# A change to a kernel

A Trainium2 kernel in Tile. Each change is traced through the code before it is run; then its result is given, and at the end why.

## The inputs

From the reference program:

~~~python
D_MODEL = 1024
BATCH = 1
SEQ = 1024
DEPTH = 1
SSD_HEADS = 16
SSD_HEAD_DIM = 64
SSD_WIDTH = SSD_HEADS * SSD_HEAD_DIM
SSD_GROUPS = 2
SSD_STATE = 128
CONV_WIDTH = 4
CHUNK = 128
CONV_CH = SSD_WIDTH + 2 * SSD_GROUPS * SSD_STATE
ATT_HEADS = 16
ATT_HEAD_DIM = 64
ATT_WIDTH = ATT_HEADS * ATT_HEAD_DIM
Q_BLOCK = 128
MIX_WIDTH = SSD_WIDTH + ATT_WIDTH
IN_SIZES = (SSD_WIDTH, CONV_CH, SSD_HEADS, ATT_WIDTH, ATT_WIDTH, ATT_WIDTH, ATT_HEADS)
IN_WIDTH = sum(IN_SIZES)
D_FF = 4 * D_MODEL
EPS = 1e-5
kernel_name = "hymba_ssd_fox_sqrelu_block"
_first_inputs = setup_inputs
_narrow_inputs = setup_inputs
~~~

The reference program's inputs, by name, type and shape:

~~~text
x: float32 [1, 1024, 1024]
norm_mix_w: float32 [1, 1024]
w_in: float32 [1, 1024, 5664]
conv_w: float32 [1, 4, 1536]
conv_b: float32 [1, 1536]
dt_bias: float32 [1, 16]
a_log: float32 [1, 16]
d_skip: float32 [1, 16]
ssd_norm_w: float32 [1, 1024]
f_bias: float32 [1, 16]
w_out: float32 [1, 2048, 1024]
norm_mlp_w: float32 [1, 1024]
w_up: float32 [1, 1024, 4096]
w_down: float32 [1, 4096, 1024]
norm_final_w: float32 [1024]
~~~

## The kernel

This version passes the check below. Parts that the changes do not touch are left out, as marked.

~~~python
# ... lines 1 to 3 stand in the diff
from concourse import mybir
from concourse._compat import with_exitstack
from concourse.masks import make_identity
F32 = mybir.dt.float32
F32R = mybir.dt.float32r
BF16 = mybir.dt.bfloat16
AF = mybir.ActivationFunctionType
ALU = mybir.AluOpType
AX = mybir.AxisListType
P = 128
T = 1024
D = 1024
NK = D // P
NT = T // P
SSD_W = 1024
NH = 16
HD = 64
GW = 512
GH = 8
COL_Z = 0
COL_X = 1024
COL_B = 2048
COL_C = 2304
COL_DT = 2560
COL_Q = 2576
COL_K = 3600
COL_V = 4624
COL_F = 5648
FF = 4096
NF = FF // P
EPS = 1e-5
NEG = -1e30
@with_exitstack
def tile_hymba_block(
    ctx: ExitStack,
    tc: tile.TileContext,
    x: bass.AP,
    norm_mix_w: bass.AP,
    w_in: bass.AP,
    conv_w: bass.AP,
    conv_b: bass.AP,
    dt_bias: bass.AP,
    a_log: bass.AP,
    d_skip: bass.AP,
    ssd_norm_w: bass.AP,
    f_bias: bass.AP,
    w_out: bass.AP,
    norm_mlp_w: bass.AP,
    w_up: bass.AP,
    w_down: bass.AP,
    norm_final_w: bass.AP,
    out: bass.AP,
):
    nc = tc.nc
    xin = x[0]
    win = w_in[0]
    wout = w_out[0]
# ... lines 61 to 63 left out
    cp = ctx.enter_context(tc.tile_pool(name="cp", bufs=1))
    mp = ctx.enter_context(tc.tile_pool(name="mp", bufs=1))
    sp = ctx.enter_context(tc.tile_pool(name="sp", bufs=2))
    dp = ctx.enter_context(tc.tile_pool(name="dp", bufs=1, space=bass.MemoryType.DRAM))
    pp = ctx.enter_context(tc.tile_pool(name="pp", bufs=1, space=bass.MemoryType.PSUM))
    BUFS = {"hT": 16, "ws": 2, "w": 6, "q": 12, "v": 4, "p": 4, "p0": 4, "t": 6, "y": 2, "vt": 1}
    PBUFS = {"d": 2, "s": 3, "t": 2, "v": 1}
    def sb(tag, shape, dt, name):
        return mp.tile(shape, dt, name=name, tag=tag, bufs=BUFS[tag])
    def small(shape, tag, name, bufs=4):
        return sp.tile(shape, F32, name=name, tag=tag, bufs=bufs)
    def ps(tag, name):
        return pp.tile([P, 512], F32, name=name, tag=tag, bufs=PBUFS[tag])
    def r32(ap):
        return ap.bitcast(F32)
    ident = cp.tile([P, P], F32, name="ident")
    make_identity(nc, ident)
    identb = cp.tile([P, P], BF16, name="identb")
    nc.vector.tensor_copy(identb, ident)
    ones = sb("t", [P, P], F32, "ones")
    nc.vector.memset(ones, 1.0)
    mask01 = cp.tile([P, P], F32, name="mask01")
    nc.gpsimd.affine_select(
        out=mask01, in_=ones, pattern=[[1, P]], compare_op=ALU.is_ge,
        fill=0.0, base=0, channel_multiplier=-1,
# ... lines 89 to 92 left out
    nc.gpsimd.affine_select(
        out=maskf, in_=zero, pattern=[[-1, P]], compare_op=ALU.is_ge,
        fill=NEG, base=0, channel_multiplier=1,
    )
    maskb = cp.tile([P, P], BF16, name="maskb")
# ... lines 98 to 110 left out
    def conv_wt(j, ct):
        return prm[:, j * 12 + ct:j * 12 + ct + 1]
    def conv_bs(ct):
        return prm[:, 48 + ct:49 + ct]
    def mixw(k):
        return prm[:, 60 + k:61 + k]
    def ssdw(k):
        return prm[:, 68 + k:69 + k]
    def mlpw(k):
        return prm[:, 76 + k:77 + k]
    dskip = cp.tile([P, NH], F32, name="dskip")
# ... lines 122 to 140 left out
    def wload(src, name):
        ws = sb("ws", [P, NK, P], F32, f"ws_{name}")
        if not isinstance(src, (list, tuple)):
            src = [(src, 0, P)]
        for s, a, b in src:
            nc.sync.dma_start(out=ws[:, :, a:b], in_=s)
        return ws
    def wsplit(ws, name, th="w", tl="w"):
        wh = sb(th, list(ws.shape), F32R, f"wh_{name}")
        wl = sb(tl, list(ws.shape), F32R, f"wl_{name}")
        nc.gpsimd.tensor_scalar(out=wh, in0=ws, scalar1=1.0, scalar2=1.0, op0=ALU.mult, op1=ALU.mult)
        nc.vector.tensor_tensor(out=wl, in0=ws, in1=r32(wh), op=ALU.subtract)
        return wh, wl
    def wcols(w, c0, n=P):
        return w[:, c0:c0 + n].rearrange("(k p) c -> p k c", p=P)
    def norm_transpose(src_tiles, wt, hh, hl, th, name):
        for k in range(NK):
            pt = ps(("s", "t")[k % 2], f"nt_{name}_{th}_{k}")
# ... lines 159 to 162 left out
            dh = hh[k][:, th * 512:(th + 1) * 512]
            dl = hl[k][:, th * 512:(th + 1) * 512]
# ... lines 165 to 168 left out
    hh = [sb("hT", [P, T], F32R, f"hh{k}") for k in range(NK)]
    hl = [sb("hT", [P, T], F32R, f"hl{k}") for k in range(NK)]
    for th in range(2):
        xs_t = []
        for ti in range(4):
            tt = th * 4 + ti
            xt = sb("q", [P, D], F32, f"x{tt}")
            nc.sync.dma_start(out=xt, in_=xin[tt * P:(tt + 1) * P, :])
            sq = sb("p", [P, D], F32, f"xsq{tt}")
            ss = small([P, 1], "ss1", f"ss_x{tt}")
            nc.scalar.activation(sq, xt, AF.Square, accum_out=ss)
            rs = rstd_of(ss, D, f"x{tt}")
# ... lines 181 to 183 left out
    def proj_T(wh, wl, name, m=P):
        res = []
        for th in range(2):
            pd = ps("d", f"pj_{name}_{th}")
            n = 0
            for k in range(NK):
                for a, b in ((wh, hh), (wh, hl), (wl, hh)):
                    nc.tensor.matmul(
                        pd[:m], a[:, k, :], b[k][:, th * 512:(th + 1) * 512],
                        start=(n == 0), stop=(n == 3 * NK - 1),
                    )
                    n += 1
            res.append(pd)
            yield th, pd
    wdt = sb("p0", [P, NK, 32], F32, "wdt")
    nc.sync.dma_start(out=wdt[:, :, 0:16], in_=wcols(win, COL_DT, 16))
    nc.sync.dma_start(out=wdt[:, :, 16:32], in_=wcols(win, COL_F, 16))
    wdh = sb("p0", [P, NK, 32], F32R, "wdh")
    nc.gpsimd.tensor_scalar(out=wdh, in0=wdt, scalar1=1.0, scalar2=1.0, op0=ALU.mult, op1=ALU.mult)
    wdl = sb("p0", [P, NK, 32], F32R, "wdl")
    nc.vector.tensor_tensor(out=wdl, in0=wdt, in1=r32(wdh), op=ALU.subtract)
    raw_t = sb("q", [32, T], F32, "g_raw")
    for th, pd in proj_T(wdh, wdl, "dtf", 32):
        nc.scalar.copy(raw_t[:, th * 512:(th + 1) * 512], pd[:32])
    def gates():
        g3 = [P, NT, 32]
        pt = ps("t", "g_tr")
# ... lines 211 to 215 left out
        v_t = sb("p0", g3, F32, "g_v")
        nc.vector.tensor_tensor(out=v_t, in0=pt3, in1=row(hbias), op=ALU.add)
        nc.vector.tensor_tensor(out=v_t, in0=v_t, in1=row(hsgn), op=ALU.mult)
        e_t = sb("p0", g3, F32, "g_e")
        nc.vector.scalar_tensor_tensor(out=e_t, in0=v_t, scalar=-1.0, in1=v_t, op0=ALU.mult, op1=ALU.max)
        nc.scalar.activation(e_t, e_t, AF.Exp, scale=-1.0)
        s_t = sb("p0", g3, F32, "g_s")
        nc.vector.tensor_scalar_add(s_t, e_t, 2.0)
        nc.vector.reciprocal(s_t, s_t)
        nc.vector.tensor_tensor(out=s_t, in0=s_t, in1=e_t, op=ALU.mult)
        s2_t = sb("p0", g3, F32, "g_s2")
        nc.vector.tensor_tensor(out=s2_t, in0=s_t, in1=s_t, op=ALU.mult)
        l_t = e_t
        nc.vector.tensor_scalar_mul(l_t, s2_t, 2.0 / 15.0)
        for m in (13, 11, 9, 7, 5, 3):
            nc.vector.scalar_tensor_tensor(
                out=l_t, in0=l_t, scalar=2.0 / m, in1=s2_t, op0=ALU.add, op1=ALU.mult
            )
        nc.vector.scalar_tensor_tensor(out=l_t, in0=l_t, scalar=2.0, in1=s_t, op0=ALU.add, op1=ALU.mult)
        nc.vector.scalar_tensor_tensor(out=s_t, in0=v_t, scalar=0.0, in1=l_t, op0=ALU.max, op1=ALU.add)
        nc.vector.tensor_tensor(out=v_t, in0=s_t, in1=row(hdec), op=ALU.mult)
        sp_t = cp.tile([P, NT, NH], F32, name="g_sp")
        nc.vector.tensor_copy(sp_t, s_t[:, :, 0:NH])
        a_t = sb("q", [32, T], F32, "g_a")
        for hf in range(2):
            pa = ps("t", f"g_at{hf}")
            for c in range(4):
                nc.tensor.transpose(pa[0:32, c * P:(c + 1) * P], v_t[:, hf * 4 + c, :], ident)
            nc.scalar.copy(a_t[:, hf * 512:(hf + 1) * 512], pa[0:32])
        return sp_t, a_t
    sp_t, a_t = gates()
    on_t = sb("q", [32, T], F32, "g_on")
    nc.vector.memset(on_t, 1.0)
    c_t = sb("q", [32, T], F32, "g_c")
    nc.vector.tensor_tensor_scan(
        out=c_t, data0=on_t, data1=a_t, initial=0.0, op0=ALU.mult, op1=ALU.add
    )
    nc.vector.memset(on_t.rearrange("h (c l) -> h c l", l=P)[:, :, 0:1], 0.0)
    cum_t = sb("q", [32, T], F32, "g_cum")
    nc.vector.tensor_tensor_scan(
        out=cum_t, data0=on_t, data1=a_t, initial=0.0, op0=ALU.mult, op1=ALU.add
    )
    cum_d = dp.tile([16, T], F32, name="cum_d")
    nc.sync.dma_start(out=cum_d, in_=cum_t[0:16])
    cq_d = dp.tile([16, 4, T], F32, name="cq_d")
    ck_d = dp.tile([16, 4, T], F32, name="ck_d")
    c1 = sb("q", [32, T], F32R, "g_c1")
    nc.vector.tensor_copy(c1, c_t)
    c2 = sb("q", [32, T], F32R, "g_c2")
    nc.vector.tensor_tensor(out=c2, in0=c_t, in1=r32(c1), op=ALU.subtract)
    onr = sb("q", [32, T], F32R, "g_onr")
    nc.vector.tensor_scalar(out=onr, in0=c_t, scalar1=0.0, scalar2=1.0, op0=ALU.mult, op1=ALU.add)
    nc.sync.dma_start(out=cq_d[:, 0, :], in_=r32(c1[16:32]))
    nc.sync.dma_start(out=cq_d[:, 1, :], in_=r32(onr[16:32]))
    nc.sync.dma_start(out=cq_d[:, 2, :], in_=r32(c2[16:32]))
    nc.sync.dma_start(out=cq_d[:, 3, :], in_=r32(onr[16:32]))
    n1 = sb("q", [32, T], F32R, "g_n1")
    nc.vector.tensor_scalar_mul(n1, r32(c1), -1.0)
    n2 = sb("q", [32, T], F32R, "g_n2")
    nc.vector.tensor_scalar_mul(n2, r32(c2), -1.0)
    nc.sync.dma_start(out=ck_d[:, 0, :], in_=r32(onr[16:32]))
    nc.sync.dma_start(out=ck_d[:, 1, :], in_=r32(n1[16:32]))
    nc.sync.dma_start(out=ck_d[:, 2, :], in_=r32(onr[16:32]))
    nc.sync.dma_start(out=ck_d[:, 3, :], in_=r32(n2[16:32]))
    ce_d = dp.tile([16, NT], F32, name="ce_d")
    nc.sync.dma_start(
        out=ce_d, in_=cum_t[0:16].rearrange("h (c l) -> h c l", l=P)[:, :, P - 1]
    )
    cdb = cp.tile([P, NH, NT], F32, name="cdb")
    nc.sync.dma_start(
        out=cdb.rearrange("p h c -> p (h c)"),
        in_=ce_d.rearrange("h c -> (h c)").partition_broadcast(P),
    )
    pt = ps("t", "tq_cum")
    for c in range(NT):
        nc.tensor.transpose(pt[:, c * 32:(c + 1) * 32], cum_t[:, c * P:(c + 1) * P], ident[0:32, 0:32])
    tq = {"dt": sp_t}
    for nm in ("cum", "ecum", "dec"):
        tq[nm] = cp.tile([P, NT, NH], F32, name=f"tq_{nm}")
    nc.vector.tensor_copy(tq["cum"], pt[:, 0:256].rearrange("p (c h) -> p c h", h=32)[:, :, 0:NH])
    nc.scalar.activation(tq["ecum"], tq["cum"], AF.Exp)
    nc.vector.tensor_tensor(
        out=tq["dec"], in0=cdb.rearrange("p h c -> p c h"), in1=tq["cum"], op=ALU.subtract
    )
# ... lines 300 to 354 stand in the diff
                    wh, wl = whs[k // 4]
# ... lines 356 to 423 stand in the diff
                else:
                    nc.gpsimd.tensor_tensor(
                        out=nxt.rearrange("p (h d) -> p h d", d=HD),
                        in0=prev.rearrange("p (h d) -> p h d", d=HD),
# ... lines 428 to 622 stand in the diff
        nts = []
        for ti in range(4):
            tt = th * 4 + ti
            nt = sb("p", [P, D], F32, f"hn{tt}")
            ss = small([P, 1], "ss1", f"ss_m{tt}")
            nc.scalar.activation(nt, h1[tt], AF.Square, accum_out=ss)
            rs = rstd_of(ss, D, f"m{tt}")
            nc.vector.tensor_scalar_mul(nt, h1[tt], rs)
            nts.append(nt)
        norm_transpose(nts, mlpw, gh, gl, th, "m")
    wfb = sb("ws", [P, D], F32, "wfb")
    nc.sync.dma_start(out=wfb, in_=norm_final_w.partition_broadcast(P))
    FC = 2
    def mlp_up(c):
        us = []
        for f in range(FC):
            ff = c * FC + f
            ws = wload(wcols(wup, ff * P), f"up{ff}")
            wh, wl = wsplit(ws, f"up{ff}")
            row = []
            for th in range(2):
                pd = ps("d", f"pu{ff}_{th}")
                n = 0
                for k in range(NK):
                    for a, b in ((wh, gh), (wh, gl), (wl, gh)):
                        nc.tensor.matmul(
                            pd, a[:, k, :], b[k][:, th * 512:(th + 1) * 512],
                            start=(n == 0), stop=(n == 3 * NK - 1),
                        )
                        n += 1
                u = sb("t", [P, 512], F32, f"u{ff}_{th}")
                nc.scalar.activation(u, pd, AF.Relu)
                nc.gpsimd.tensor_tensor(out=u, in0=u, in1=u, op=ALU.mult)
                uu = sb("hT" if th == 0 else "p", [P, 2, 512], F32R, f"uu{ff}_{th}")
                nc.scalar.copy(uu[:, 0, :], u)
                nc.vector.tensor_tensor(out=uu[:, 1, :], in0=u, in1=r32(uu[:, 0, :]), op=ALU.subtract)
                row.append(uu)
            us.append(row)
        return us
    def mlp_wd(c):
        wd = []
        for f in range(FC):
            ff = c * FC + f
            ws = sb("ws", [P, D], F32, f"wsd{ff}")
            nc.sync.dma_start(out=ws, in_=wdown[ff * P:(ff + 1) * P, :])
            tg = "w" if c == NCH - 1 else "hT"
            wd.append(wsplit(ws, f"dn{ff}", th=tg, tl=tg))
        return wd
    def mlp_down(c, us, wd):
        for tt in range(NT):
            for dh in range(2):
                pd = ps("s", f"pn{c}_{tt}_{dh}")
                n = 0
                for f in range(FC):
                    a = us[f][tt // 4]
                    wh, wl = wd[f]
                    sl = slice((tt % 4) * P, (tt % 4 + 1) * P)
                    for ui, w in ((0, wh), (0, wl), (1, wh)):
                        nc.tensor.matmul(
                            pd, a[:, ui, sl], w[:, dh * 512:(dh + 1) * 512],
# ... lines 683 to 685 left out
                dst = h1[tt][:, dh * 512:(dh + 1) * 512]
                nc.vector.tensor_tensor(out=dst, in0=dst, in1=pd, op=ALU.add)
    NCH = NF // FC
    us = mlp_up(0)
    for c in range(NCH):
        wd = mlp_wd(c)
        nxt = mlp_up(c + 1) if c + 1 < NCH else None
        mlp_down(c, us, wd)
        us = nxt
    for tt in range(NT):
        ss = small([P, 1], "ss1", f"ss_f{tt}")
        sq = sb("p", [P, D], F32, f"fsq{tt}")
        nc.scalar.activation(sq, h1[tt], AF.Square, accum_out=ss)
        rs = rstd_of(ss, D, f"f{tt}")
        nc.vector.scalar_tensor_tensor(
            out=sq, in0=h1[tt], scalar=rs, in1=wfb, op0=ALU.mult, op1=ALU.mult
# ... lines 702 to 708 left out
def kernel(**inputs):
# ... lines 710 to 716 left out
    for name in _INS:
        a = _np.ascontiguousarray(inputs[name])
        arrays[f"in_{name}_dram"] = a
        args.append(
            nc.dram_tensor(f"in_{name}_dram", a.shape, _mybir.dt.from_np(a.dtype), kind="ExternalInput").ap()
        )
    for i, (shape, dtype) in enumerate(_OUTS):
        dt = _mybir.dt.from_np(_np.dtype(dtype))
        args.append(nc.dram_tensor(f"out_{i}_dram", shape, dt, kind="ExternalOutput").ap())
# ... lines 726 to 730 left out
~~~

## The check

Each version is built for the chip and then run in the instruction-level simulator with its race detector on. The run must end, and the outputs must be finite and agree with the reference within bounds. A version can fail by a data race, a semaphore race, a deadlock, NaN or inf, wrong values, a read of memory that it has not written, or a refusal by the build. The simulator fills memory that was never written with NaN and refuses most reads of bytes that still belong to an earlier tile. Tile gives a tile its slot at its first write; tiles of one tag take their slots in the order in which the code first writes them, while other ready work may be reordered; a deadlock over slots is found when the kernel is built.

## Change 1, to the kernel above

~~~diff
--- before.py
+++ after.py
@@ -1,3 +1,4 @@
+from collections import deque
 from contextlib import ExitStack
 import concourse.bass as bass
 import concourse.tile as tile
@@ -300,55 +301,127 @@
     nc.scalar.activation(tq["dec"], tq["dec"], AF.Exp)
     nc.scalar.activation(cdb, cdb, AF.Exp)
     yT_d = dp.tile([2 * SSD_W, T], F32, name="yT_d")
-    def xbc_tile(ct, name, tag="q"):
-        ws = wload(wcols(win, COL_X + ct * P), name)
-        wh, wl = wsplit(ws, name)
-        raw = sb("p", [P, T], F32, f"raw_{name}")
-        for th, pd in proj_T(wh, wl, name):
-            nc.scalar.copy(raw[:, th * 512:(th + 1) * 512], pd)
-        acc = sb("p", [P, T], F32, f"acc_{name}")
-        nc.gpsimd.tensor_scalar(
-            out=acc, in0=raw, scalar1=conv_wt(3, ct), scalar2=conv_bs(ct), op0=ALU.mult, op1=ALU.add
-        )
-        for s in (1, 2, 3):
-            nc.vector.scalar_tensor_tensor(
-                out=acc[:, s:], in0=raw[:, :T - s], scalar=conv_wt(3 - s, ct), in1=acc[:, s:],
-                op0=ALU.mult, op1=ALU.add,
+    pin = [False]
+    def mm(out, lhsT, rhs, start=True, stop=True):
+        i = nc.tensor.matmul(out, lhsT, rhs, start=start, stop=stop)
+        if pin[0]:
+            tc.keep_in_program_order(i)
+    def tr(out, in_, idn):
+        i = nc.tensor.transpose(out, in_, idn)
+        if pin[0]:
+            tc.keep_in_program_order(i)
+    queue = deque()
+    cur = [None]
+    def push(prep, body):
+        queue.append([prep, body, None, False])
+    def prepare(job):
+        if not job[3]:
+            job[2] = job[0]() if job[0] else None
+            job[3] = True
+    def fill(n):
+        while n > 0:
+            if cur[0] is None:
+                if not queue:
+                    return
+                job = queue.popleft()
+                prepare(job)
+                for nxt in list(queue)[:2]:
+                    prepare(nxt)
+                cur[0] = job[1](job[2])
+            try:
+                next(cur[0])
+                n -= 1
+            except StopIteration:
+                cur[0] = None
+    def drain():
+        fill(1 << 30)
+    def proj_mm(wh, wl, name, done):
+        for th in range(2):
+            pd = ps("d", f"pj_{name}_{th}")
+            n = 0
+            for k in range(NK):
+                for a, b in ((wh, hh), (wh, hl), (wl, hh)):
+                    mm(pd, a[:, k, :], b[k][:, th * 512:(th + 1) * 512], n == 0, n == 3 * NK - 1)
+                    n += 1
+                    if n < 3 * NK:
+                        yield
+            done(th, pd)
+            yield
+    def prep_cols(src, name):
+        return lambda: wsplit(wload(src, name), name)
+    def xbc_job(ct, name, res):
+        def body(w):
+            raw = sb("p", [P, T], F32, f"raw_{name}")
+            def done(th, pd):
+                nc.scalar.copy(raw[:, th * 512:(th + 1) * 512], pd)
+            yield from proj_mm(*w, name, done)
+            acc = sb("p", [P, T], F32, f"acc_{name}")
+            nc.gpsimd.tensor_scalar(
+                out=acc, in0=raw, scalar1=conv_wt(3, ct), scalar2=conv_bs(ct), op0=ALU.mult, op1=ALU.add
             )
-        o = sb(tag, [P, T], F32, f"xbc_{name}")
-        nc.scalar.activation(o, acc, AF.Silu)
-        return o
-    def ssd_inputs(g):
-        bT = xbc_tile(8 + g, f"b{g}")
-        cT = xbc_tile(10 + g, f"c{g}")
-        bn = sb("q", [P, NT, P], F32, f"bn{g}")
-        for hf in range(2):
-            pt = ps("t", f"pbn{g}_{hf}")
-            for c in range(4):
-                cc = hf * 4 + c
-                nc.tensor.transpose(pt[:, c * P:(c + 1) * P], bT[:, cc * P:(cc + 1) * P], ident)
-            nc.scalar.copy(bn[:, hf * 4:hf * 4 + 4, :].rearrange("p c n -> p (c n)"), pt)
-        cbm = sb("q", [P, NT, P], F32, f"cbm{g}")
-        for hf in range(2):
-            pc = ps("s", f"pcb{g}_{hf}")
-            for c in range(4):
-                tsl = slice((hf * 4 + c) * P, (hf * 4 + c + 1) * P)
-                nc.tensor.matmul(pc[:, c * P:(c + 1) * P], bT[:, tsl], cT[:, tsl], start=True, stop=True)
-            nc.vector.tensor_tensor(
-                out=cbm[:, hf * 4:hf * 4 + 4, :], in0=pc.rearrange("p (c l) -> p c l", l=P),
-                in1=mask01.unsqueeze(1).to_broadcast([P, 4, P]), op=ALU.mult,
-            )
-        xT = [xbc_tile(4 * g + i, f"x{g}_{i}") for i in range(4)]
-        z = [sb("v", [P, 2, GW], F32, f"z{g}_{i}") for i in range(4)]
-        for cb in range(2):
+            for s in (1, 2, 3):
+                nc.vector.scalar_tensor_tensor(
+                    out=acc[:, s:], in0=raw[:, :T - s], scalar=conv_wt(3 - s, ct), in1=acc[:, s:],
+                    op0=ALU.mult, op1=ALU.add,
+                )
+            o = sb("q", [P, T], F32, f"xbc_{name}")
+            nc.scalar.activation(o, acc, AF.Silu)
+            res[name[:-1] if name[0] != "x" else name[2:]] = o
+        push(prep_cols(wcols(win, COL_X + ct * P), name), body)
+    def bc_job(g, res):
+        def body(_):
+            bT, cT = res["b"], res["c"]
+            bn = sb("q", [P, NT, P], F32, f"bn{g}")
+            for hf in range(2):
+                pt = ps("t", f"pbn{g}_{hf}")
+                for c in range(4):
+                    cc = hf * 4 + c
+                    tr(pt[:, c * P:(c + 1) * P], bT[:, cc * P:(cc + 1) * P], ident)
+                    if c % 2:
+                        yield
+                nc.scalar.copy(bn[:, hf * 4:hf * 4 + 4, :].rearrange("p c n -> p (c n)"), pt)
+            cbm = sb("q", [P, NT, P], F32, f"cbm{g}")
+            for hf in range(2):
+                pc = ps("t", f"pcb{g}_{hf}")
+                for c in range(4):
+                    tsl = slice((hf * 4 + c) * P, (hf * 4 + c + 1) * P)
+                    mm(pc[:, c * P:(c + 1) * P], bT[:, tsl], cT[:, tsl])
+                    yield
+                nc.vector.tensor_tensor(
+                    out=cbm[:, hf * 4:hf * 4 + 4, :], in0=pc.rearrange("p (c l) -> p c l", l=P),
+                    in1=mask01.unsqueeze(1).to_broadcast([P, 4, P]), op=ALU.mult,
+                )
+            res["bn"], res["cbm"] = bn, cbm
+        push(None, body)
+    def xbc_jobs(g):
+        res = {}
+        xbc_start(g, res)
+        xbc_rest(g, res)
+        return res
+    def xbc_start(g, res):
+        xbc_job(8 + g, f"b{g}", res)
+        xbc_job(10 + g, f"c{g}", res)
+        xbc_job(4 * g, f"x{g}0", res)
+        bc_job(g, res)
+        xbc_job(4 * g + 1, f"x{g}1", res)
+    def xbc_rest(g, res):
+        xbc_job(4 * g + 2, f"x{g}2", res)
+        xbc_job(4 * g + 3, f"x{g}3", res)
+    def z_job(g, cb, tts, z):
+        def prep():
             whs = []
             for kh in range(2):
                 c0 = COL_Z + g * GW + cb * 256
                 src = win[kh * 512:(kh + 1) * 512, c0:c0 + 256].rearrange("(k p) c -> p k c", p=P)
-                ws = sb("ws", [P, 4, 256], F32, f"wsz{g}_{cb}_{kh}")
+                nm = f"z{g}_{cb}_{tts[0]}_{kh}"
+                ws = sb("ws", [P, 4, 256], F32, f"ws{nm}")
                 nc.sync.dma_start(out=ws, in_=src)
-                whs.append(wsplit(ws, f"z{g}_{cb}_{kh}"))
-            for tt in range(NT):
+                whs.append(wsplit(ws, nm))
+            return whs
+        def body(whs):
+            for tt in tts:
+                if tt // 2 not in z:
+                    z[tt // 2] = sb("v", [P, 2, GW], F32, f"z{g}_{tt // 2}")
                 pd = ps("d", f"pz{g}_{cb}_{tt}")
                 n = 0
                 for k in range(NK):
@@ -356,68 +429,75 @@
                     lh = hh[k][:, tt * P:(tt + 1) * P]
                     ll = hl[k][:, tt * P:(tt + 1) * P]
                     for a, b in ((lh, wh), (lh, wl), (ll, wh)):
-                        nc.tensor.matmul(
-                            pd[:, :256], a, b[:, k % 4, :], start=(n == 0), stop=(n == 3 * NK - 1)
-                        )
+                        mm(pd[:, :256], a, b[:, k % 4, :], n == 0, n == 3 * NK - 1)
                         n += 1
+                        if n % 2 == 0 and n < 3 * NK:
+                            yield
                 nc.scalar.activation(z[tt // 2][:, tt % 2, cb * 256:(cb + 1) * 256], pd[:, :256], AF.Silu)
-        return cT, cbm, bn, xT, z
-    def ssd_scan(g, cT, cbm, bn, xT, z):
+                yield
+        push(prep, body)
+    def hb3(ap):
+        return ap.unsqueeze(2).to_broadcast([P, GH, HD])
+    def ssd_scan(g, res, z, nfill):
         h0 = g * GH
+        cT, cbm, bn = res["c"], res["cbm"], res["bn"]
+        xT = [res[str(i)] for i in range(4)]
+        eb, xd, py_in = {}, {}, {}
+        def decay(c):
+            e = sb("p", [P, GH, P], F32, f"eb{g}_{c}")
+            nc.sync.dma_start(out=e, in_=cum_d[h0:h0 + GH, c * P:(c + 1) * P].partition_broadcast(P))
+            for h in range(GH):
+                cs = tq["cum"][:, c, h0 + h:h0 + h + 1]
+                nc.vector.tensor_scalar(
+                    out=e[:, h, :], in0=e[:, h, :], scalar1=cs, scalar2=cs, op0=ALU.min, op1=ALU.subtract
+                )
+            nc.scalar.activation(e, e, AF.Exp)
+            nc.gpsimd.tensor_tensor(
+                out=e, in0=e, in1=cbm[:, c, :].unsqueeze(1).to_broadcast([P, GH, P]), op=ALU.mult
+            )
+            eb[c] = e
+        def inputs(c):
+            px = ps("t", f"px{g}_{c}")
+            for i in range(4):
+                tr(px[:, i * P:(i + 1) * P], xT[i][:, c * P:(c + 1) * P], ident)
+            px3 = px.rearrange("p (h d) -> p h d", d=HD)
+            xdt = sb("t", [P, GH, HD], F32, f"xdt{g}_{c}")
+            nc.vector.tensor_tensor(out=xdt, in0=px3, in1=hb3(tq["dt"][:, c, h0:h0 + GH]), op=ALU.mult)
+            dxs = sb("y", [P, GH, HD], F32, f"dxs{g}_{c}")
+            nc.vector.tensor_tensor(out=dxs, in0=px3, in1=hb3(dskip[:, h0:h0 + GH]), op=ALU.mult)
+            xdec = None
+            if c < NT - 1:
+                xdec = sb("t", [P, GH, HD], F32, f"xdec{g}_{c}")
+                nc.gpsimd.tensor_tensor(
+                    out=xdec, in0=xdt, in1=hb3(tq["dec"][:, c, h0:h0 + GH]), op=ALU.mult
+                )
+            xd[c] = xdt, dxs, xdec
+        def put(c):
+            yf = py_in.pop(c)
+            py = ps("v", f"py{g}_{c}")
+            for i in range(4):
+                tr(py[:, i * P:(i + 1) * P], yf[:, i * P:(i + 1) * P], ident)
+            yt = sb("p0", [P, 4, P], F32, f"yt{g}_{c}")
+            nc.scalar.copy(yt.rearrange("p i t -> p (i t)"), py)
+            nc.sync.dma_start(
+                out=yT_d[g * GW:(g + 1) * GW, c * P:(c + 1) * P].rearrange("(i p) t -> p i t", p=P), in_=yt
+            )
+        decay(0)
+        inputs(0)
         prev = None
         for c in range(NT):
             nm = f"{g}_{c}"
             tsl = slice(c * P, (c + 1) * P)
-            eb = sb("p", [P, GH, P], F32, f"eb{nm}")
-            nc.sync.dma_start(out=eb, in_=cum_d[h0:h0 + GH, tsl].partition_broadcast(P))
-            for h in range(GH):
-                cs = tq["cum"][:, c, h0 + h:h0 + h + 1]
-                nc.vector.tensor_scalar(
-                    out=eb[:, h, :], in0=eb[:, h, :], scalar1=cs, scalar2=cs,
-                    op0=ALU.min, op1=ALU.subtract,
-                )
-            nc.scalar.activation(eb, eb, AF.Exp)
-            nc.gpsimd.tensor_tensor(
-                out=eb, in0=eb, in1=cbm[:, c, :].unsqueeze(1).to_broadcast([P, GH, P]), op=ALU.mult
-            )
-            px = ps("t", f"px{nm}")
-            for i in range(4):
-                nc.tensor.transpose(px[:, i * P:(i + 1) * P], xT[i][:, tsl], ident)
-            px3 = px.rearrange("p (h d) -> p h d", d=HD)
-            def hb3(ap):
-                return ap.unsqueeze(2).to_broadcast([P, GH, HD])
-            xdt = sb("t", [P, GH, HD], F32, f"xdt{nm}")
-            nc.vector.tensor_tensor(out=xdt, in0=px3, in1=hb3(tq["dt"][:, c, h0:h0 + GH]), op=ALU.mult)
-            dxs = sb("y", [P, GH, HD], F32, f"dxs{nm}")
-            nc.vector.tensor_tensor(out=dxs, in0=px3, in1=hb3(dskip[:, h0:h0 + GH]), op=ALU.mult)
-            pb = ps("s", f"pb{nm}")
-            for h in range(GH):
-                nc.tensor.matmul(
-                    pb[:, h * HD:(h + 1) * HD], eb[:, h, :], xdt[:, h, :], start=True, stop=True
-                )
-            t1 = dxs
-            if c > 0:
-                po = ps("s", f"po{nm}")
-                nc.tensor.matmul(po, cT[:, tsl], prev, start=True, stop=True)
-                t2 = sb("t", [P, GH, HD], F32, f"yo{nm}")
-                nc.vector.tensor_tensor(
-                    out=t2, in0=po.rearrange("p (h d) -> p h d", d=HD),
-                    in1=hb3(tq["ecum"][:, c, h0:h0 + GH]), op=ALU.mult,
-                )
-                nc.gpsimd.tensor_tensor(out=dxs, in0=dxs, in1=t2, op=ALU.add)
-            y = sb("t", [P, GH, HD], F32, f"y{nm}")
-            yf = y.rearrange("p h d -> p (h d)")
-            nc.vector.tensor_tensor(
-                out=yf, in0=pb, in1=t1.rearrange("p h d -> p (h d)"), op=ALU.add
-            )
-            nc.vector.tensor_tensor(out=yf, in0=yf, in1=z[c // 2][:, c % 2, :], op=ALU.mult)
+            if c + 1 < NT:
+                decay(c + 1)
+            fill(nfill[0])
+            if c + 1 < NT:
+                inputs(c + 1)
+            xdt, dxs, xdec = xd.pop(c)
+            e = eb.pop(c)
             if c < NT - 1:
-                xdec = sb("t", [P, GH, HD], F32, f"xdec{nm}")
-                nc.gpsimd.tensor_tensor(out=xdec, in0=xdt, in1=hb3(tq["dec"][:, c, h0:h0 + GH]), op=ALU.mult)
                 pa = ps("s", f"pa{nm}")
-                nc.tensor.matmul(
-                    pa, bn[:, c, :], xdec.rearrange("p h d -> p (h d)"), start=True, stop=True
-                )
+                mm(pa, bn[:, c, :], xdec.rearrange("p h d -> p (h d)"))
                 nxt = sb("t", [P, GW], F32, f"st{nm}")
                 if c == 0:
                     nc.scalar.copy(nxt, pa)
@@ -428,195 +508,300 @@
                         in1=hb3(cdb[:, h0:h0 + GH, c]), op=ALU.mult,
                     )
                     nc.vector.tensor_tensor(out=nxt, in0=nxt, in1=pa, op=ALU.add)
+            if c > 0:
+                po = ps("s", f"po{nm}")
+                mm(po, cT[:, tsl], prev)
+                t2 = sb("p0", [P, GH, HD], F32, f"yo{nm}")
+                nc.vector.tensor_tensor(
+                    out=t2, in0=po.rearrange("p (h d) -> p h d", d=HD),
+                    in1=hb3(tq["ecum"][:, c, h0:h0 + GH]), op=ALU.mult,
+                )
+                nc.gpsimd.tensor_tensor(out=dxs, in0=dxs, in1=t2, op=ALU.add)
+            fill(nfill[1])
+            pb = ps("s", f"pb{nm}")
+            for h in range(GH):
+                mm(pb[:, h * HD:(h + 1) * HD], e[:, h, :], xdt[:, h, :])
+            if c < NT - 1:
                 prev = nxt
+            yf = sb("p0", [P, GW], F32, f"y{nm}")
+            nc.vector.tensor_tensor(out=yf, in0=pb, in1=dxs.rearrange("p h d -> p (h d)"), op=ALU.add)
+            nc.vector.tensor_tensor(out=yf, in0=yf, in1=z[c // 2][:, c % 2, :], op=ALU.mult)
             ss = small([P, 1], "ss1", f"ss_{nm}")
-            sq = sb("p0", [P, GW], F32, f"ysq{nm}")
-            nc.scalar.activation(sq, yf, AF.Square, accum_out=ss)
+            nc.scalar.activation(e[:, 0:4, :].rearrange("p h l -> p (h l)"), yf, AF.Square, accum_out=ss)
             rs = rstd_of(ss, GW, f"s{nm}")
             nc.scalar.activation(yf, yf, AF.Copy, scale=rs)
-            py = ps("v", f"py{nm}")
-            for i in range(4):
-                nc.tensor.transpose(py[:, i * P:(i + 1) * P], yf[:, i * P:(i + 1) * P], ident)
-            yt = sb("p0", [P, 4, P], F32, f"yt{nm}")
-            nc.scalar.copy(yt.rearrange("p i t -> p (i t)"), py)
-            nc.sync.dma_start(
-                out=yT_d[g * GW:(g + 1) * GW, tsl].rearrange("(i p) t -> p i t", p=P), in_=yt
+            py_in[c] = yf
+            if c > 0:
+                put(c - 1)
+            fill(nfill[2])
+        fill(nfill[0])
+        put(NT - 1)
+    qks, vs = {}, {}
+    def qk_job(h):
+        def body(w):
+            q1 = sb("q", [P, T], F32R, f"q1_{h}")
+            q2 = sb("q", [P, T], F32R, f"q2_{h}")
+            k1 = sb("q", [P, T], F32R, f"k1_{h}")
+            k2 = sb("q", [P, T], F32R, f"k2_{h}")
+            nc.gpsimd.dma_start(out=q2[64:68, :], in_=cq_d[h])
+            nc.gpsimd.dma_start(out=k2[64:68, :], in_=ck_d[h])
+            def done(th, pd):
+                s = slice(th * 512, (th + 1) * 512)
+                nc.scalar.activation(q1[0:64, s], pd[0:64], AF.Copy, scale=0.125)
+                nc.scalar.copy(k1[64:128, s], pd[64:128])
+                nc.vector.scalar_tensor_tensor(
+                    out=q1[64:128, s], in0=pd[0:64], scalar=0.125, in1=r32(q1[0:64, s]),
+                    op0=ALU.mult, op1=ALU.subtract,
+                )
+                nc.vector.tensor_tensor(
+                    out=k2[0:64, s], in0=pd[64:128], in1=r32(k1[64:128, s]), op=ALU.subtract
+                )
+                for o, i in ((q2, q1[0:64]), (k1, k1[64:128])):
+                    nc.gpsimd.tensor_scalar(
+                        out=o[0:64, s], in0=r32(i[:, s]), scalar1=1.0, scalar2=1.0,
+                        op0=ALU.mult, op1=ALU.mult,
+                    )
+            yield from proj_mm(*w, f"qk{h}", done)
+            qks[h] = q1, q2, k1, k2
+        push(
+            prep_cols(
+                [(wcols(win, COL_Q + h * HD, HD), 0, HD), (wcols(win, COL_K + h * HD, HD), HD, P)], f"qk{h}"
+            ),
+            body,
+        )
+    def v_job(pr):
+        def body(w):
+            v2 = [sb("v", [P, NT, P], F32R, f"v{pr}_{a}") for a in range(2)]
+            vts = []
+            def done(hf, pd):
+                vt = sb("vt", [P, 512], F32, f"vt{pr}_{hf}")
+                nc.scalar.copy(vt, pd)
+                vts.append(vt)
+            def turn(hf):
+                pt = ps("d", f"pv{pr}_{hf}")
+                for j in range(4):
+                    tr(pt[:, j * P:(j + 1) * P], vts[hf][:, j * P:(j + 1) * P], ident)
+                p3 = pt.rearrange("p (j e) -> p j e", e=P)
+                for a in range(2):
+                    src = p3[:, :, a * HD:(a + 1) * HD]
+                    dh = v2[a][:, hf * 4:hf * 4 + 4, 0:HD]
+                    dl = v2[a][:, hf * 4:hf * 4 + 4, HD:P]
+                    nc.scalar.copy(dh, src)
+                    nc.vector.tensor_tensor(out=dl, in0=src, in1=r32(dh), op=ALU.subtract)
+            n = 0
+            for _ in proj_mm(*w, f"v{pr}", done):
+                n += 1
+                if n == 36:
+                    turn(0)
+                yield
+            yield
+            yield
+            turn(1)
+            vs[pr] = v2
+        push(prep_cols(wcols(win, COL_V + pr * P), f"v{pr}"), body)
+    scores = {}
+    def s_unit(h, i):
+        q1, q2, k1, k2 = qks[h]
+        nm = f"{h}_{i}"
+        qs = slice(i * P, (i + 1) * P)
+        n = (i + 1) * P
+        pt = sb("p", [P, T], F32, f"p{nm}") if i >= 4 else sb("p0", [P, 512], F32, f"p{nm}")
+        nb = (n + 511) // 512
+        mx = small([P, 2], "mx", f"mx{nm}")
+        sm = small([P, 2], "sm", f"sm{nm}")
+        ss = []
+        for b in range(nb):
+            b0, b1 = b * 512, min(n, b * 512 + 512)
+            w = b1 - b0
+            last = b == nb - 1
+            s = ps("s", f"s{nm}_{b}")
+            mm(s[:, :w], q1[:, qs], k1[:, b0:b1], True, False)
+            mm(s[:, :w], q2[0:68, qs], k2[0:68, b0:b1], False, not last)
+            if last:
+                mm(s[:, w - P:w], identb, maskb, False, True)
+            nc.vector.reduce_max(out=mx[:, b:b + 1], in_=s[:, :w], axis=AX.X)
+            ss.append((s, b0, w))
+        if nb == 1:
+            nc.vector.tensor_scalar_mul(mx[:, 0:1], mx[:, 0:1], -1.0)
+        else:
+            nc.vector.tensor_scalar(
+                out=mx[:, 0:1], in0=mx[:, 0:1], scalar1=mx[:, 1:2], scalar2=-1.0,
+                op0=ALU.max, op1=ALU.mult,
             )
-    def qk_proj(h):
-        ws = wload(
-            [(wcols(win, COL_Q + h * HD, HD), 0, HD), (wcols(win, COL_K + h * HD, HD), HD, P)], f"qk{h}"
+        for b, (s, b0, w) in enumerate(ss):
+            nc.scalar.activation(
+                pt[:, b0:b0 + w], s[:, :w], AF.Exp, bias=mx[:, 0:1], accum_out=sm[:, b:b + 1]
+            )
+        rs = small([P, 1], "rs", f"rs{nm}")
+        if nb == 1:
+            nc.vector.reciprocal(rs, sm[:, 0:1])
+        else:
+            nc.vector.tensor_tensor(out=rs, in0=sm[:, 0:1], in1=sm[:, 1:2], op=ALU.add)
+            nc.vector.reciprocal(rs, rs)
+        nc.gpsimd.tensor_scalar(
+            out=pt[:, :n], in0=pt[:, :n], scalar1=rs, scalar2=1.0, op0=ALU.mult, op1=ALU.mult
         )
-        wh, wl = wsplit(ws, f"qk{h}")
-        q1 = sb("q", [P, T], F32R, f"q1_{h}")
-        q2 = sb("q", [P, T], F32R, f"q2_{h}")
-        k1 = sb("q", [P, T], F32R, f"k1_{h}")
-        k2 = sb("q", [P, T], F32R, f"k2_{h}")
-        nc.gpsimd.dma_start(out=q2[64:68, :], in_=cq_d[h])
-        nc.gpsimd.dma_start(out=k2[64:68, :], in_=ck_d[h])
-        for th, pd in proj_T(wh, wl, f"qk{h}"):
-            s = slice(th * 512, (th + 1) * 512)
-            nc.scalar.activation(q1[0:64, s], pd[0:64], AF.Copy, scale=0.125)
-            nc.scalar.copy(k1[64:128, s], pd[64:128])
-            nc.vector.scalar_tensor_tensor(
-                out=q1[64:128, s], in0=pd[0:64], scalar=0.125, in1=r32(q1[0:64, s]),
-                op0=ALU.mult, op1=ALU.subtract,
-            )
-            nc.vector.tensor_tensor(out=k2[0:64, s], in0=pd[64:128], in1=r32(k1[64:128, s]), op=ALU.subtract)
-        for o, i in ((q2, q1[0:64]), (k1, k1[64:128])):
-            nc.gpsimd.tensor_scalar(
-                out=o[0:64], in0=r32(i), scalar1=1.0, scalar2=1.0, op0=ALU.mult, op1=ALU.mult
-            )
-        return q1, q2, k1, k2
-    def v_proj(pr):
-        ws = wload(wcols(win, COL_V + pr * P), f"v{pr}")
-        wh, wl = wsplit(ws, f"v{pr}")
-        vs = [sb("v", [P, NT, P], F32R, f"v{pr}_{a}") for a in range(2)]
-        for hf, pd in proj_T(wh, wl, f"v{pr}"):
-            vt = sb("vt", [P, 512], F32, f"vt{pr}_{hf}")
-            nc.scalar.copy(vt, pd)
-            pt = ps("d", f"pv{pr}_{hf}")
-            for j in range(4):
-                nc.tensor.transpose(pt[:, j * P:(j + 1) * P], vt[:, j * P:(j + 1) * P], ident)
-            p3 = pt.rearrange("p (j e) -> p j e", e=P)
-            for a in range(2):
-                src = p3[:, :, a * HD:(a + 1) * HD]
-                dh = vs[a][:, hf * 4:hf * 4 + 4, 0:HD]
-                dl = vs[a][:, hf * 4:hf * 4 + 4, HD:P]
-                nc.scalar.copy(dh, src)
-                nc.vector.tensor_tensor(out=dl, in0=src, in1=r32(dh), op=ALU.subtract)
-        return vs
-    def attend(h, qk, v):
-        q1, q2, k1, k2 = qk
-        for g in range(2):
-            pts = []
-            for ii in range(4):
-                i = g * 4 + ii
-                nm = f"{h}_{i}"
-                qs = slice(i * P, (i + 1) * P)
-                n = (i + 1) * P
-                pt = sb("p", [P, T], F32, f"p{nm}") if g else sb("p0", [P, 512], F32, f"p{nm}")
-                nb = (n + 511) // 512
-                mx = small([P, 2], "mx", f"mx{nm}")
-                sm = small([P, 2], "sm", f"sm{nm}")
-                ss = []
-                for b in range(nb):
-                    b0, b1 = b * 512, min(n, b * 512 + 512)
-                    w = b1 - b0
-                    last = b == nb - 1
-                    s = ps("s", f"s{nm}_{b}")
-                    nc.tensor.matmul(s[:, :w], q1[:, qs], k1[:, b0:b1], start=True, stop=False)
-                    nc.tensor.matmul(s[:, :w], q2[0:68, qs], k2[0:68, b0:b1], start=False, stop=not last)
-                    if last:
-                        nc.tensor.matmul(s[:, w - P:w], identb, maskb, start=False, stop=True)
-                    nc.vector.reduce_max(out=mx[:, b:b + 1], in_=s[:, :w], axis=AX.X)
-                    ss.append((s, b0, w))
-                if nb == 1:
-                    nc.vector.tensor_scalar_mul(mx[:, 0:1], mx[:, 0:1], -1.0)
-                else:
-                    nc.vector.tensor_scalar(
-                        out=mx[:, 0:1], in0=mx[:, 0:1], scalar1=mx[:, 1:2], scalar2=-1.0,
-                        op0=ALU.max, op1=ALU.mult,
-                    )
-                for b, (s, b0, w) in enumerate(ss):
-                    nc.scalar.activation(
-                        pt[:, b0:b0 + w], s[:, :w], AF.Exp, bias=mx[:, 0:1], accum_out=sm[:, b:b + 1]
-                    )
-                rs = small([P, 1], "rs", f"rs{nm}")
-                if nb == 1:
-                    nc.vector.reciprocal(rs, sm[:, 0:1])
-                else:
-                    nc.vector.tensor_tensor(out=rs, in0=sm[:, 0:1], in1=sm[:, 1:2], op=ALU.add)
-                    nc.vector.reciprocal(rs, rs)
-                nc.gpsimd.tensor_scalar(
-                    out=pt[:, :n], in0=pt[:, :n], scalar1=rs, scalar2=1.0, op0=ALU.mult, op1=ALU.mult
-                )
-                pts.append(pt)
-            po = ps("v", f"o{h}_{g}")
-            nj = 4 * g + 4
-            for j in range(nj):
-                i0 = max(0, j - 4 * g)
-                w0 = i0 * P
-                tp = ps("t", f"tp{h}_{g}_{j}")
-                for ii in range(i0, 4):
-                    nc.tensor.transpose(tp[:, ii * P:(ii + 1) * P], pts[ii][:, j * P:(j + 1) * P], ident)
-                ph = sb("t", [P, 512], F32R, f"ph{h}_{g}_{j}")
-                pl = sb("t", [P, 512], F32R, f"pl{h}_{g}_{j}")
-                nc.scalar.copy(ph[:, w0:], tp[:, w0:])
-                nc.vector.tensor_tensor(out=pl[:, w0:], in0=tp[:, w0:], in1=r32(ph[:, w0:]), op=ALU.subtract)
-                nc.tensor.matmul(po[:, w0:], v[:, j, :], ph[:, w0:], start=(j == 0), stop=False)
-                nc.tensor.matmul(po[:, w0:], v[:, j, :], pl[:, w0:], start=False, stop=(j == nj - 1))
+        scores[h, i] = pt
+    turned = {}
+    def tp_step(h, g, j):
+        i0 = max(0, j - 4 * g)
+        w0 = i0 * P
+        tp = ps("t", f"tp{h}_{g}_{j}")
+        for ii in range(i0, 4):
+            tr(tp[:, ii * P:(ii + 1) * P], scores[h, 4 * g + ii][:, j * P:(j + 1) * P], ident)
+        ph = sb("t", [P, 512], F32R, f"ph{h}_{g}_{j}")
+        pl = sb("t", [P, 512], F32R, f"pl{h}_{g}_{j}")
+        nc.scalar.copy(ph[:, w0:], tp[:, w0:])
+        nc.vector.tensor_tensor(out=pl[:, w0:], in0=tp[:, w0:], in1=r32(ph[:, w0:]), op=ALU.subtract)
+        turned[h, g, j] = ph, pl, w0
+    pos = {}
+    def pv_step(h, g, j):
+        nj = 4 * g + 4
+        v = vs[h // 2][h % 2]
+        if j == 0:
+            pos[h, g] = ps("v", f"o{h}_{g}")
+        po = pos[h, g]
+        ph, pl, w0 = turned.pop((h, g, j))
+        mm(po[:, w0:], v[:, j, :], ph[:, w0:], j == 0, False)
+        mm(po[:, w0:], v[:, j, :], pl[:, w0:], False, j == nj - 1)
+        if j == nj - 1:
             ob = sb("y", [64, 512], F32, f"ob{h}_{g}")
             nc.scalar.copy(ob, po[64:128])
             nc.vector.tensor_tensor(out=ob, in0=ob, in1=po[0:64], op=ALU.add)
             nc.sync.dma_start(
                 out=yT_d[SSD_W + h * HD:SSD_W + (h + 1) * HD, g * 512:(g + 1) * 512], in_=ob
             )
-    sin0 = ssd_inputs(0)
-    ssd_scan(0, *sin0)
-    sin1 = ssd_inputs(1)
-    ssd_scan(1, *sin1)
-    vs, qks = {}, {}
-    AHEAD = 2
-    def project(h):
-        if h < NH:
-            if h % 2 == 0:
-                vs[h // 2] = v_proj(h // 2)
-            qks[h] = qk_proj(h)
-    for h in range(AHEAD):
-        project(h)
-    for h in range(NH):
-        attend(h, qks.pop(h), vs[h // 2][h % 2])
-        project(h + AHEAD)
-    h1 = []
-    for tt in range(NT):
-        t = sb("q", [P, D], F32, f"h1_{tt}")
-        nc.sync.dma_start(out=t, in_=xin[tt * P:(tt + 1) * P, :])
-        h1.append(t)
+    def s_cost(i):
+        c = 0
+        for b0 in range(0, (i + 1) * P, 512):
+            w = min((i + 1) * P - b0, 512)
+            c += 2 * max(w, 256)
+        return c + P
     EG = 4
-    for eg in range(16 // EG):
-        wo = []
-        for e in range(EG):
-            ee = eg * EG + e
-            ws = sb("ws", [P, D], F32, f"wso{ee}")
-            nc.sync.dma_start(out=ws, in_=wout[ee * P:(ee + 1) * P, :])
-            wh = sb("hT", [P, D], F32R, f"who{ee}")
-            wl = sb("hT", [P, D], F32R, f"wlo{ee}")
-            nc.gpsimd.tensor_scalar(out=wh, in0=ws, scalar1=1.0, scalar2=1.0, op0=ALU.mult, op1=ALU.mult)
-            nc.vector.tensor_tensor(out=wl, in0=ws, in1=r32(wh), op=ALU.subtract)
-            wo.append((wh, wl))
-        for th in range(2):
-            ys = []
+    h1 = {}
+    def oproj_jobs(eg):
+        def prep():
+            wo = []
             for e in range(EG):
                 ee = eg * EG + e
-                yr = sb("ws", [P, 512], F32, f"yr{ee}_{th}")
-                nc.sync.dma_start(out=yr, in_=yT_d[ee * P:(ee + 1) * P, th * 512:(th + 1) * 512])
-                yy = sb(("w", "v", "p", "w")[eg], [P, 2, 512], F32R, f"yy{ee}_{th}")
-                if ee < 8:
-                    nc.scalar.activation(yy[:, 0, :], yr, AF.Copy, scale=ssdw(ee))
-                    nc.vector.scalar_tensor_tensor(
-                        out=yy[:, 1, :], in0=yr, scalar=ssdw(ee), in1=r32(yy[:, 0, :]),
-                        op0=ALU.mult, op1=ALU.subtract,
-                    )
-                else:
-                    nc.scalar.copy(yy[:, 0, :], yr)
-                    nc.vector.tensor_tensor(out=yy[:, 1, :], in0=yr, in1=r32(yy[:, 0, :]), op=ALU.subtract)
-                ys.append(yy)
-            for ti in range(4):
-                tt = th * 4 + ti
-                for dh in range(2):
-                    pd = ps("d", f"po{eg}_{tt}_{dh}")
-                    n = 0
-                    for e in range(EG):
-                        a = ys[e]
-                        wh, wl = wo[e]
-                        for yi, w in ((0, wh), (0, wl), (1, wh)):
-                            nc.tensor.matmul(
-                                pd, a[:, yi, ti * P:(ti + 1) * P], w[:, dh * 512:(dh + 1) * 512],
-                                start=(n == 0), stop=(n == 3 * EG - 1),
-                            )
-                            n += 1
-                    dst = h1[tt][:, dh * 512:(dh + 1) * 512]
-                    nc.vector.tensor_tensor(out=dst, in0=dst, in1=pd, op=ALU.add)
+                ws = sb("ws", [P, D], F32, f"wso{ee}")
+                nc.sync.dma_start(out=ws, in_=wout[ee * P:(ee + 1) * P, :])
+                wo.append(wsplit(ws, f"o{ee}", th="hT", tl="hT"))
+            return wo
+        def body(wo):
+            for th in range(2):
+                ys = []
+                for e in range(EG):
+                    ee = eg * EG + e
+                    yr = sb("ws", [P, 512], F32, f"yr{ee}_{th}")
+                    nc.sync.dma_start(out=yr, in_=yT_d[ee * P:(ee + 1) * P, th * 512:(th + 1) * 512])
+                    yy = sb(("w", "v", "p", "w")[eg], [P, 2, 512], F32R, f"yy{ee}_{th}")
+                    if ee < 8:
+                        nc.scalar.activation(yy[:, 0, :], yr, AF.Copy, scale=ssdw(ee))
+                        nc.vector.scalar_tensor_tensor(
+                            out=yy[:, 1, :], in0=yr, scalar=ssdw(ee), in1=r32(yy[:, 0, :]),
+                            op0=ALU.mult, op1=ALU.subtract,
+                        )
+                    else:
+                        nc.scalar.copy(yy[:, 0, :], yr)
+                        nc.vector.tensor_tensor(out=yy[:, 1, :], in0=yr, in1=r32(yy[:, 0, :]), op=ALU.subtract)
+                    ys.append(yy)
+                for ti in range(4):
+                    tt = th * 4 + ti
+                    if tt not in h1:
+                        h1[tt] = sb("q", [P, D], F32, f"h1_{tt}")
+                        nc.sync.dma_start(out=h1[tt], in_=xin[tt * P:(tt + 1) * P, :])
+                    for dh in range(2):
+                        pd = ps("d", f"po{eg}_{tt}_{dh}")
+                        n = 0
+                        for e in range(EG):
+                            a = ys[e]
+                            wh, wl = wo[e]
+                            for yi, w in ((0, wh), (0, wl), (1, wh)):
+                                mm(
+                                    pd, a[:, yi, ti * P:(ti + 1) * P], w[:, dh * 512:(dh + 1) * 512],
+                                    n == 0, n == 3 * EG - 1,
+                                )
+                                n += 1
+                                if n < 3 * EG:
+                                    yield
+                        dst = h1[tt][:, dh * 512:(dh + 1) * 512]
+                        nc.vector.tensor_tensor(out=dst, in0=dst, in1=pd, op=ALU.add)
+                        yield
+        push(prep, body)
+    res0 = xbc_jobs(0)
+    drain()
+    z0 = {}
+    z_job(0, 0, range(NT), z0)
+    z_job(0, 1, range(NT), z0)
+    drain()
+    pin[0] = True
+    res1 = {}
+    xbc_start(1, res1)
+    ssd_scan(0, res0, z0, (9, 8, 8))
+    xbc_rest(1, res1)
+    drain()
+    z1 = {}
+    z_job(1, 0, range(4), z1)
+    z_job(1, 1, range(4), z1)
+    drain()
+    z_job(1, 0, range(4, NT), z1)
+    z_job(1, 1, range(4, NT), z1)
+    qk_job(0)
+    v_job(0)
+    ssd_scan(1, res1, z1, (8, 8, 8))
+    drain()
+    qk_job(1)
+    for i in range(6):
+        s_unit(0, i)
+        fill(8)
+    drain()
+    steps = [(h, g, j) for h in range(NH) for g in range(2) for j in range(4 * g + 4)]
+    plan = {}
+    for h in range(NH):
+        plan[h, 0, 0] = (h, 6)
+        plan[h, 0, 1] = (h, 7)
+        if h + 1 < NH:
+            for i, j in ((0, 1), (1, 2), (2, 3), (3, 4), (4, 6), (5, 7)):
+                plan[h, 1, j] = (h + 1, i)
+    def width(h, g, j):
+        return 512 - P * max(0, j - 4 * g)
+    own = {}
+    for n, st in enumerate(steps):
+        c = 2 * width(*st)
+        if n + 1 < len(steps):
+            c += width(*steps[n + 1])
+        if st in plan:
+            c += s_cost(plan[st][1])
+        own[st] = c
+    target = sum(own[st] for st in steps if st[0] == 3) / 12 + 6 * 512
+    debt = 0.0
+    tp_step(*steps[0])
+    for n, st in enumerate(steps):
+        h, g, j = st
+        if g == 0 and j == 0:
+            if h + 2 < NH:
+                qk_job(h + 2)
+                if h % 2 == 0:
+                    v_job(h // 2 + 1)
+            elif h + 2 == NH:
+                oproj_jobs(0)
+        if n + 1 < len(steps):
+            tp_step(*steps[n + 1])
+        debt += max(0.0, target - own[st])
+        a = int(debt / 512 / 2)
+        fill(a)
+        if st in plan:
+            s_unit(*plan[st])
+        b = int(debt / 512) - a
+        fill(b)
+        debt -= 512 * (a + b)
+        pv_step(*st)
+    pin[0] = False
+    drain()
+    for eg in range(1, 4):
+        oproj_jobs(eg)
+    drain()
     gh = [sb("hT", [P, T], F32R, f"gh{k}") for k in range(NK)]
     gl = [sb("q" if k < 4 else "v", [P, T], F32R, f"gl{k}") for k in range(NK)]
     for th in range(2):
~~~

### Trace

1. Hunks in order.
- Imports `deque`.
- `mm`/`tr` wrappers call `tc.keep_in_program_order` while `pin[0]` is set. `fill` prepares the popped job plus the next two (tags ws 2, w 6). `xbc_job`, `bc_job` (`pcb` moves from PSUM s to t) and `z_job` become generators.
- `ssd_scan` issues `decay` and `inputs` one chunk ahead (p 4, t 6, y 2) and delays `put`.
- `t2` and `yf` move to p0, and Square writes into `e`. qk, v and attention are split into steps. `oproj_jobs` puts weights (ws, hT 16) in `prep` and `yr` (ws) in `body`. A new driver follows.

2. Does every dictionary key exist when read? `"b0"[:-1]` is "b", `"x12"[2:]` is "2". `proj_mm` yields 23+1 per half, 48 per job. `bc_job` yields 4+8, a four-tile z job 48, `v_job` 50. Each scan starts after a `drain()`, so `res` is full. In scan 1, `z[2]` is read at c=4 after 4·24+16=112 units; both z jobs are through by 96. The Trainium skill does not say what `keep_in_program_order` does, and it is taken as pinning TensorE order.

3. Do attention jobs finish in time? `own` for head 3 is 3328, 3200, 640, 768, 1536, 2176, 2176, 2432, 2560, 1024, 2304, 2432, sum 24576. So `target` is 2048+3072=5120 and a head grants (61440−24576)/512=72 units. A pair of heads pushes 48+50+48=146 against 144 granted, a lag of 2 per pair.
- `qks[2]` is done at unit 48, needed near 72+31.
- `vs[4]` is done at 438+98=536, needed after 576.
- `vs[7]` is done at 974, needed after 1008.
- `qks[15]` is done at 1022, needed at step (14,1,1), about 1008+31.

`tp_step(h,1,0)`, issued at (h,0,3), finds scores 4 to 7. `tp_step(h+1,0,0)`, issued at (h,1,7), finds 0 to 3. Tracing raises no missing key.

4. Slots in scan 0.
- Tag q holds c, cbm, bn and four x tiles, 7. `xbc_start(1)` adds b, c, x10, bn1, cbm1, making 12. `xbc_x11` comes after the `pcb` matmuls, the last readers of b.
- Tag p: `e(c)`, `e(c+1)`, `raw`, `acc`, 4.
- Tag t: two `xdt`, two `xdec`, `prev`, `nxt`, 6.
- Tag p0: `yf(c-1)`, `t2`, `yf(c)`, `yt`, 4 at most.
- PSUM t: one open `pbn`/`pcb` plus `px`, 2.

The Square write into `e[:, 0:4, :]` is 4·128=512 columns, matching `yf`. It depends on `yf`, hence on the `pb` matmuls that read `e`. All counts fit.

5. Do the weight prefetches before attention block anything? Two z jobs ask for 8 w tiles against 6 slots. Tiles 7 and 8 stall and hold their ws tile. The first z body uses only w tiles 1 to 4, PSUM d and tag v, never ws or w, so it completes and frees four slots. In scan 1 `turn(0)` first writes `v2` at unit 96+48+36=180, inside c=7, when `z1[0..2]` are free.

6. `v_job` with vt at 1 slot: `turn(0)` at n=36 reads `vt_0`, and `done(1)` writes `vt_1` at n=48. PSUM d holds the open `pd` and `pv`, 2 of 2. In `done` of `qk_job`, GpSimd reads `q1[0:64, s]` and `k1[64:128, s]` in SBUF, both written by ScalarE a few lines above.

7. Attention slots. Score (h+1,4) takes p at step (h,1,6); score (h,4) was last read by `tp_step(h,1,4)`, issued at step (h,1,3). Scores (h+1,0..3) take p0 from step (h,1,1), after `tp_step(h,0,3)`. `oproj_jobs(0)` is pushed at h=14. Its 8 hT tiles stall until `hh`/`hl` are released by the `qk15` matmuls, whose weights were prepared earlier and whose body needs no ws. `h1` takes 8 q slots beside the 4 of head 15, 12 of 12. This part can be scheduled.

8. The tail is `for eg in range(1, 4): oproj_jobs(eg)` then `drain()`. `fill` pops eg=1 and runs `prepare(job)`. Then `for nxt in list(queue)[:2]: prepare(nxt)` prepares eg=2 and eg=3, all before `body` of eg=1. Each prep runs `wsplit(ws, f"o{ee}", th="hT", tl="hT")` four times, 8 hT tiles. Code order of first writes:
- hT: o4..o7 (8 tiles), o8..o11 (8), o12..o15 (8).
- ws: `wso4` … `wso15`, then `yr4_0`.

Can the third set get slots? Once `hh`, `hl` and the eg=0 weights are released, 16 hT slots are free, and o4..o11 take all 16. `wh_o12` is the 17th.

9. Following it through.
- An hT slot frees only when `mm(pd, a[:, yi, ...], w[:, ...])` of eg=1 has finished with an o4..o7 tile, or eg=2 with its own.
- Those matmuls read `yy4_0`, written from `yr4_0 = sb("ws", ...)`. The eg=2 matmuls need `yr8_0`, later still.
- `yr4_0` is first written after `wso14` and `wso15` in tag order.
- `wso12` and `wso13` occupy both ws slots, and `wso12` is released only after `tensor_scalar(out=wh, in0=ws...)` writes `wh_o12`.

So `wh_o12` needs the eg=1 matmuls, they need `yr4_0`, that needs a ws slot behind `wso14`, and that needs `wh_o12`. Reordering other work frees neither tag, and `pin[0] = False` plays no part. The old loop avoided this because it wrote `yr` of each eg before the next eg's `wso`, so a stalled split never stood ahead of a needed `yr`.

10. Remaining places. `oproj` eg=0 reads `yT_d` rows 0 to 511, written by `put` of group 0. eg=2 and 3 read rows from 1024, written by `pv_step` before the final drain. `po` is read at `po[:, :prev]` order unchanged: `mm(po, cT[:, tsl], prev)` runs before `prev = nxt`. The PSUM start and stop flags match the removed code. `h1[tt]` as a dictionary serves the later indexed reads. Tag and slot counts are unchanged and no tag's largest tile grows, so space does not grow. Lines 159 to 168 and `rstd_of` are left out and not relied on.

11. Weighing. Tracing should finish without a missing key (steps 2, 3), with a residual doubt over the pinning call. The slot cycle of steps 8 and 9 between hT and ws holds on every schedule and should be found when the kernel is built, before any simulation could show a race or wrong values. The forecast is a deadlock over slots at `wh_o12` and `yr4_0`.

Verdict before the run: it deadlocks (chance of passing: 4 in 100).

### Result

The version deadlocked.

~~~text
DeadlockException: Deadlock detected!
Tile wso14_9477 (needed by I-9478, InstDMACopy from kernel.py::688) is waiting for a slot of tag 'ws' of pool 'mp' (bufs=2); all of that tag's slots are held by wso12_9465, wso13_9471.
Tile wh_o12_9467 (needed by I-9469, InstTensorScalarPtr from kernel.py::152) is waiting for a slot of tag 'hT' of pool 'mp' (bufs=16); all of that tag's slots are held by wh_o10_9455, wh_o11_9461, wh_o4_9419, wh_o5_9425, wh_o6_9431, wh_o7_9437, wh_o8_9443, wh_o9_9449, wl_o10_9456, wl_o11_9462, wl_o4_9420, wl_o5_9426, wl_o6_9432, wl_o7_9438, wl_o8_9444, wl_o9_9450.
If the tiles on a line above must be live at the same time, raise bufs= for their tag or give some of them another tag.
  line 911, in kernel: with _tile.TileContext(nc) as tc:
~~~

## Trying a fix

Steps 8 and 9 found this cycle. The message's `ws` line has `wso14` behind `wso12` and `wso13`; its `hT` line has `wh_o12` behind all 16 tiles of o4 to o11. Draining after each push writes every group's `yr` before the next group's `wso`.

~~~diff
--- before.py
+++ after.py
@@ -802,5 +802,5 @@
     for eg in range(1, 4):
         oproj_jobs(eg)
-    drain()
+        drain()
     gh = [sb("hT", [P, T], F32R, f"gh{k}") for k in range(NK)]
     gl = [sb("q" if k < 4 else "v", [P, T], F32R, f"gl{k}") for k in range(NK)]
~~~

With one group queued, the two-job lookahead finds nothing. A new group's 8 `hT` tiles join at most 8 of its predecessor, whose `yr` tiles and matmuls already stand earlier in code. Counts and space do not grow, and the `yy` tags rotate as in the old loop. The failed build printed no other waiting tag. The remaining risk is a race or wrong values in the pipelined scan or attention, which no simulation has yet exercised. Chance of passing: 87 in 100.

The patched version passed the check.

The run confirms that draining each group removes the slot cycle and that the outputs pass; nothing was run on a chip. The patch cures the fault for the check and adds no wait of its own. It gives up writing the weight splits of groups 2 and 3 before the preceding body. A lookahead of one job in `for nxt in list(queue)[:2]:` would be another place, by count.

## Why change 1 failed

The deciding rule is Tile's and stands in the check's description: tiles of one tag are first written in the order in which the code writes them. A later group's stalled weight load therefore holds back an activation load of the same tag that stands after it in code. Before the change, the loop over `eg` wrote all of one group's `yr` tiles before the next group's `wso` tiles, so such a stall never stood ahead of them.

On a chip. The build stops while the instructions are being ordered, so no program exists and nothing reaches a chip.

The trace in hindsight. Steps 8 and 9 decided it, and they hold. One false quote stands in step 10: "`po` is read at `po[:, :prev]`". No such line exists; the code has `mm(po, cT[:, tsl], prev)` and reads all of `po` through `po.rearrange`. The counts of steps 2 and 3 recompute (24576, 5120, 72, 536, 974, 1022). Step 2 took the meaning of `keep_in_program_order` as an assumption; the failed build shows that tracing finished, and the patched version keeps the pinning and passes. Step 10's range of left-out lines is loose: 159 to 162 and 165 to 168 are left out, while the `dh` and `dl` lines between them are printed.

To carry over. When a change prefetches the weights of later jobs ahead of the current job's body, count the prefetched tiles against `bufs` of their tag. Then check whether the body that frees those slots needs a tile of a tag whose earlier writes in code order are stalled on the same prefetch.
